# A change to a kernel

A Trainium2 kernel in raw Bass. Each change is traced through the code before it is run; then its result is given, and at the end why.

## The inputs

From the reference program:

~~~python
D_MODEL = 1024
BATCH = 1
SEQ = 512
DEPTH = 2
DEC_BATCH = 8
DEC_SEQ = 1
PAST_LEN = 2048
PAGE_SIZE = 128
EPS = 1e-6
N_SUB = 3
MACARON_W = 0.5
D_FF = 2816
HG_HEADS = 8
HG_KEY = 128
HG_VAL = 128
HG_WIDTH = HG_HEADS * HG_VAL
HG_CHUNK = 64
SSM_HEADS = 16
SSM_HEAD_DIM = 64
SSM_INNER = SSM_HEADS * SSM_HEAD_DIM
SSM_GROUPS = 4
SSM_STATE = 128
SSM_CONV = 4
SSM_CONV_CH = SSM_INNER + 2 * SSM_GROUPS * SSM_STATE
SSM_CHUNK = 64
AB_SIZES = (HG_HEADS * HG_KEY, HG_HEADS * HG_KEY, HG_WIDTH, HG_WIDTH, SSM_INNER, SSM_CONV_CH, SSM_HEADS)
AB_IN = sum(AB_SIZES)
AB_OUT = HG_WIDTH + SSM_INNER
MLA_HEADS = 16
MLA_Q_RANK = 512
MLA_KV_RANK = 256
MLA_NOPE = 128
MLA_ROPE = 64
MLA_V = 128
MLA_SCALE = (MLA_NOPE + MLA_ROPE) ** -0.5
ROPE_THETA = 10000.0
Q_BLOCK = 128
kernel_name = "hgrn2_ssd_mla_macaron_adaln_step"
F32 = jnp.float32
~~~

The reference program's inputs, by name, type and shape:

~~~text
x_prompt: float32 [1, 512, 1024]
x_sample: float32 [8, 1, 1024]
c_prompt: float32 [1, 1024]
c_sample: float32 [8, 1024]
state_hgrn: float32 [8, 8, 128, 128]
state_ssm: float32 [8, 16, 128, 64]
state_conv: float32 [8, 3, 2048]
cache_ckv: float32 [160, 128, 256]
cache_kpe: float32 [160, 128, 64]
page_table: int32 [8, 16]
ada_w: float32 [2, 1024, 9216]
ada_b: float32 [2, 9216]
norm_pre: float32 [2, 3, 1024]
norm_post: float32 [2, 3, 1024]
ffn_wg: float32 [2, 2, 1024, 2816]
ffn_wu: float32 [2, 2, 1024, 2816]
ffn_wd: float32 [2, 2, 2816, 1024]
w_in_ab: float32 [1024, 7184]
w_out_ab: float32 [2048, 1024]
hg_lb_logits: float32 [3, 1024]
hg_norm: float32 [1024]
ssm_conv_w: float32 [4, 2048]
ssm_conv_b: float32 [2048]
ssm_dt_bias: float32 [16]
ssm_a_log: float32 [16]
ssm_d: float32 [16]
ssm_norm: float32 [1024]
mla_w_dq: float32 [1024, 512]
mla_g_q: float32 [512]
mla_w_uq: float32 [512, 3072]
mla_w_dkv: float32 [1024, 320]
mla_g_kv: float32 [256]
mla_w_uk: float32 [256, 16, 128]
mla_w_uv: float32 [256, 16, 128]
mla_w_o: float32 [2048, 1024]
~~~

## The kernel

This version passes the check below. Parts that the changes do not touch are left out, as marked.

~~~python
from contextlib import ExitStack
import numpy as np
# ... lines 3 to 8 stand in the diff
AX_X = mybir.AxisListType.X
P = 128
D = 1024
DC = D // P
NP_ = 512
NB = 8
T = NP_ + NB
HT = T // 2
FC = 2816 // P
NSEQ = 1 + NB
# ... lines 19 to 21 left out
NCH = NP_ // CH
LEVELS = (64, 32, 16, 8, 4, 2, 1)
HG = 8
# ... lines 25 to 28 left out
RC = 2
ROPE = 64
# ... lines 31 to 33 left out
QR_ = 32
QUARTERS = P // QR_
PAGE_W = 4 * PAGE + 64
# ... lines 37 to 54 stand in the diff
    put("reset", np.tile((np.arange(NP_) % CH != 0), (P, 1)))
    sel = np.zeros((NB, NB, P))
    sel[np.arange(NB), np.arange(NB)] = 1
    put("sel", sel)
    sel16 = np.zeros((16, 16, P))
    sel16[np.arange(16), np.arange(16)] = 1
    put("sel16", sel16)
    put("causal", (r[:, None] <= r[None, :]).astype(np.float32))
    put("neg", np.where(r[None, :] <= r[:, None], 0.0, NEG))
    half = ROPE // 2
    inv = (10000.0 ** (-np.arange(half, dtype=np.float32) / half)).astype(np.float32)
    pos = np.concatenate([np.arange(NP_), np.full(NB, PAST)]).astype(np.float32)
    ang = (inv[:, None] * pos[None]).astype(np.float32)
    put("cos", np.tile(np.cos(ang), (4, 1)))
    put("sin", np.concatenate([-np.sin(ang), np.sin(ang)] * 2))
    perm = np.zeros((P, P))
    perm[(r // ROPE) * ROPE + (r + half) % ROPE, r] = 1
    put("perm", perm)
    put("fold", (r[:, None] % QR_ == r[None, :] % QR_).astype(np.float32))
    own = np.full((QR_, NB, NB), NEG)
    own[:, np.arange(NB), np.arange(NB)] = 0
    put("own", own)
    masks = np.zeros((P, len(LEVELS), P), np.int32)
# ... lines 78 to 84 stand in the diff
    LOADS["mod"] = 0
    n = NMOD // 3
    for layer in range(2):
        for sub in range(3):
            s = layer * 3 + sub
            if sub != 1:
                LOADS["up", s] = n
# ... lines 92 to 104 left out
            LOADS["down", s] = n
# ... lines 106 to 108 left out
def build_program(nc, A, O):
    ctx = ExitStack()
# ... lines 111 to 124 stand in the diff
        GM = sb("post_scale", [P, DC, NSEQ])
        CS = sb("silu_c", [P, DC, QR_])
        W = sb("weight_ring", [P, 2, WS * P])
        AD = sb("ada_chunks", [P, 3 * DC * P])
# ... lines 129 to 138 stand in the diff
                self.t, self.at = t, start
            def take(self, *shape, rows=P):
                n = int(np.prod(shape))
                ap = self.t[0:rows, self.at:self.at + n]
                self.at += n
                assert self.at <= self.t.shape[1], self.at
                if len(shape) == 1:
                    return ap
# ... lines 147 to 155 stand in the diff
        ar = Arena(BIG)
        OC = ar.take(16, T)
# ... lines 158 to 171 left out
        VS = ar.take(P, rows=NB)
        AT = ar.take(NCH, P)
# ... lines 174 to 180 stand in the diff
        ar = Arena(BIG, mix0)
        CW = ar.take(SG_, 4, 5)
# ... lines 183 to 209 left out
        EA = ar.take(GH, NB)
        SS = ar.take(NCH, GH, HD)
# ... lines 212 to 218 stand in the diff
        SUU = CV[:, 0:2, :]
        ar = Arena(BIG, mix0)
# ... lines 221 to 223 left out
        KPE = ar.take(T)
# ... lines 225 to 231 left out
        QR = ar.take(T)
        QP = ar.take(T)
        QN = ar.take(2, T)
# ... lines 235 to 239 left out
        SNB = ar.take(2, 4)
        SRS = ar.take(2, 4)
        SRI = ar.take(2, 4)
        ar = Arena(BIG, mla0)
# ... lines 244 to 246 left out
        PTO = ar.take(QR_, rows=NB)
        DST = ar.take(8)
        ROW = ar.take(QR_ + P, rows=1)
# ... lines 250 to 257 stand in the diff
        TABLE = sb("page_table", [1, NB * NPAGE], I32)
        stage_done = sem("stage_done")
        const_in = sem("const_in")
        wait_passed = sem("wait_passed")
        w_arrived = [sem("w_arrived0"), sem("w_arrived1")]
        w_free = sem("w_free")
        ada_arrived = sem("ada_arrived")
        mod_ready = sem("mod_ready")
        mod_sums = sem("mod_sums")
        mod_copied = sem("mod_copied")
        pre_sq = sem("pre_sq")
        sums_ready = sem("sums_ready")
        var_ready = sem("var_ready")
# ... lines 271 to 277 stand in the diff
        y_taken = sem("y_taken")
        out_stored = sem("out_stored")
        c_exp = sem("c_exp")
        N_FENCES = 32
        vec_in = sem("vec_in")
# ... lines 283 to 359 left out
        m_cks = sem("m_cks")
# ... lines 361 to 395 left out
        def fencer(eng):
            state = [0]
            def fence():
                state[0] += 1
                eng.drain().then_inc(stage_done, 1)
                eng.wait_ge(stage_done, 3 * state[0])
            return fence
        def pair(bank, cols=HT, rows=P):
            return PS[0:rows, bank:bank + 2, 0:cols]
        def two(ap):
            return ap.rearrange("p (a b) -> p a b", a=2)
        def apart(eng):
            eng.sem_inc(wait_passed, 1)
        def w_ready(pe, base, i, jj):
# ... lines 410 to 419 stand in the diff
            sp.dma_start(NPRE[:, :, :], A["norm_pre"]).then_inc(const_in, 16)
            sp.dma_start(NPOST[:, :, :], A["norm_post"]).then_inc(const_in, 16)
            sp.dma_start(TABLE[:, :], A["page_table"]).then_inc(const_in, 16)
            def load(base, i, jj, tiles, src):
                slot = (base + jj) % 2
                sp.wait_ge(w_free, i * 2 + (base + jj + 1))
                sp.dma_start(W[:, slot, 0:tiles * P], src).then_inc(w_arrived[slot], 16)
            def ffn_up(s, f):
                base = LOADS["up", s]
                with sp.Fori(0, FC // 2) as i:
                    for jj in range(2):
                        load(base, i, jj, 2 * DC, A["ffn_gu"][i * 2 + (f * FC + jj)])
            def down(s, src, tiles, first):
                base = LOADS["down", s]
                with sp.Fori(0, DC // 2) as i:
                    for jj in range(2):
                        load(base, i, jj, tiles, src[i * 2 + (first + jj)])
                        if s < 5:
                            sp.wait_ge(mod_sums, i * 2 + ((s + 1) * 8 + jj + 1))
                            sp.dma_start(AD[:, :], A["ada_w"][i * 2 + ((s + 1) * 8 + jj)]).then_inc(ada_arrived, 16)
# ... lines 440 to 442 left out
            for layer in range(2):
# ... lines 444 to 453 left out
                else:
                    base = LOADS["latent"]
# ... lines 456 to 461 left out
                    with sp.Fori(0, NB // 2) as b:
                        for bb in range(2):
                            sp.wait_ge(k_free[bb], b + 1)
                            for pg in range(NPAGE):
                                page = sp.value_load(TABLE[0:1, bass.ds(b * (2 * NPAGE) + (bb * NPAGE + pg), 1)],
                                                     min_val=0, max_val=A["pages"].shape[0] - 1)
                                sp.dma_start(PAGES[bb][pg], A["pages"][page]).then_inc(k_in[bb], 16)
# ... lines 469 to 471 left out
                ffn_up(layer * 3 + 2, layer * 2 + 1)
                down(layer * 3 + 2, A["ffn_wd"], FC, (layer * 2 + 1) * DC)
        @block.gpsimd
        def _(pool):
            pool.sem_inc(s_stored, 1)
            pool.sem_inc(st_ok, 1)
# ... lines 478 to 483 stand in the diff
                pool.dma_start(S0, A["state_hgrn"][h]).then_inc(s_loaded, 16)
                pool.wait_ge(h_s, h + 1)
# ... lines 486 to 491 left out
                pool.sem_inc(s_stored, 1)
            pool.wait_ge(stage_done, 3 * 8)
            for dst, name in ((CW, "conv_w"), (DSK, "ssm_d"), (SNW, "ssm_norm"), (DTW, "w_dt"), (SMS[:, 0:2], "ssm_small")):
                pool.dma_start(dst, A[name]).then_inc(g_in, 16)
            with pool.Fori(0, SG_) as g:
                pool.wait_ge(g_done, g + 1)
                apart(pool)
                pool.dma_start(STC, A["state_conv"][g]).then_inc(st_in, 16)
                pool.dma_start(SM0, A["state_ssm"][g]).then_inc(st_in, 16)
# ... lines 501 to 512 left out
                pool.wait_ge(st_out, g * 80 + 80)
                pool.sem_inc(st_ok, 1)
# ... lines 515 to 520 stand in the diff
            pool.wait_ge(out_stored, 32 * HG + 32)
            pool.wait_ge(stage_done, 3 * N_FENCES)
            pool.dma_start(O["y"], X[:, :, :]).then_inc(out_stored, 16)
            pool.wait_ge(out_stored, 32 * HG + 48)
        @block.tensor
        def _(pe):
            fence = fencer(pe)
            pe.sem_inc(w_free, 2)
            def product(bank, weights, moving, rows=P):
                n = len(weights)
                for k in range(n):
                    for hf in range(2):
                        last = pe.matmul(PS[0:rows, bank + hf, 0:HT], weights[k], moving[k][:, hf * HT:(hf + 1) * HT],
                                         start=(k == 0), stop=(k == n - 1))
# ... lines 535 to 540 stand in the diff
                for k in range(DC):
                    q = k % QUARTERS
                    last = pe.matmul(PS[q * QR_:(q + 1) * QR_, 4, 0:3 * P], CS[:, k, :],
                                     weights[:, k * 3 * P:(k + 1) * 3 * P], start=(k < 4), stop=(k >= 4))
                last.then_inc(mod_sums, 1)
            def mod_fold(s, i, jj):
                pe.wait_ge(mod_copied, i * 2 + (s * 8 + jj + 1))
                for c in range(3):
                    last = pe.matmul(PS[:, 5, c * NSEQ:(c + 1) * NSEQ], MS[:, c * P:(c + 1) * P],
                                     const("fold")[:, 0:NSEQ], start=True, stop=True)
                last.then_inc(mod_ready, 1)
            def modulation():
                with pe.Fori(0, NMOD // 6) as i:
                    for jj in range(2):
                        slot = w_ready(pe, LOADS["mod"], i, jj)
                        mod_sums_of(W[:, slot, :])
                        mod_fold(0, i, jj)
                fence()
            def pre_norm(s):
                pe.wait_ge(pre_sq, DC * (s + 1))
                product(0, [ONES] * DC, rows_of(Y, DC)).then_inc(sums_ready, 1)
                fence()
# ... lines 563 to 577 stand in the diff
                with pe.Fori(0, DC // 2) as i:
                    for jj in range(2):
                        slot = w_ready(pe, base, i, jj)
                        if s < 5:
                            pe.wait_ge(ada_arrived, i * 32 + (16 * (8 * s + jj + 1)))
                            mod_sums_of(AD)
                        pe.wait_ge(y_taken, i * 2 + (s * DC + jj + 1))
                        product(2 * jj, tiles(slot, 0, nk), rows_of(src, nk)).then_inc(y_ready, 1)
                        if s < 5:
                            mod_fold(s + 1, i, jj)
                fence()
            def hgrn():
                fence()
                with pe.Fori(0, HG) as h:
                    pe.wait_ge(h_done, h + 1)
                    slot = w_ready(pe, LOADS["hgrn"], h, 0)
                    product(0, tiles(slot, 0, DC), rows_of(H, DC)).then_inc(h_proj, 1)
                    product(2, tiles(slot, DC, DC), rows_of(H, DC)).then_inc(h_proj, 1)
                    slot = w_ready(pe, LOADS["hgrn"], h, 1)
                    product(4, tiles(slot, DC, DC), rows_of(H, DC)).then_inc(h_proj, 1)
# ... lines 598 to 646 left out
            def ssm():
# ... lines 648 to 656 left out
                with pe.Fori(0, SG_) as g:
                    pe.wait_ge(g_done, g + 1)
                    slot = w_ready(pe, LOADS["ssm"], g, 0)
                    for c in range(3):
                        product(2 * c, tiles(slot, c * DC, DC), rows_of(H, DC)).then_inc(g_proj, 1)
                    slot = w_ready(pe, LOADS["ssm"], g, 1)
# ... lines 663 to 718 left out
                    product(0, [ONES] * 2, rows_of(SUU, 2)).then_inc(g_ss, 1)
                fence()
            def mla():
                base = LOADS["latent"]
                for c in range(4):
                    if c % 2 == 0:
                        slot = w_ready(pe, base, 0, c // 2)
                    product(2 * c, tiles(slot, (c % 2) * DC, DC), rows_of(H, DC)).then_inc(m_proj, 1)
                slot = w_ready(pe, base, 0, 2)
                for c in range(3):
                    pe.wait_ge(m_copy, c + 2)
                    product(2 * (c + 1), tiles(slot, c * DC, DC), rows_of(H, DC)).then_inc(m_proj, 1)
                product(0, [ONES] * 4, rows_of(Y[:, 4:8, :], 4)).then_inc(m_ss, 1)
# ... lines 732 to 737 stand in the diff
                    last = pe.transpose(PS[0:NB, 4, r * P:(r + 1) * P], CKV[:, r, NP_:T], IDENT)
                last.then_inc(m_perm, 1)
                fence()
                def head_pair(i, jj):
                    n = i * 2 + jj
                    slot = w_ready(pe, LOADS["pairs"], i, jj)
                    pe.wait_ge(p_oc, n * 2 + 2)
                    for c in range(3):
                        product(2 * c, tiles(slot, 4 * ((c + 2) % 3), 4), rows_of(CQ, 4)).then_inc(p_q, 1)
                    pe.wait_ge(p_qc, n * 3 + 3)
                    product(0, [const("perm")], [QR]).then_inc(p_perm, 1)
# ... lines 749 to 791 left out
                def decode(b2, bb):
# ... lines 793 to 795 left out
                    for j in range(4):
                        for part in range(4):
                            for q in range(QUARTERS):
# ... lines 799 to 803 left out
                                else:
                                    half = part - RC
                                    pe.matmul(out[:, half * 64:half * 64 + 64], QPB[:, half, :],
                                              page[:, 4 * PAGE:4 * PAGE + 64], start=False, stop=(half == 1))
                    own = PS[0:QR_, 1, 0:NB]
# ... lines 809 to 821 left out
                    pe.matmul(PS[:, 7, 0:1], const("fold"), DST[:, 6:7], start=True, stop=True).then_inc(b_tot, 1)
# ... lines 823 to 839 left out
                for bb in range(2):
                    pe.sem_inc(k_free[bb], 1)
# ... lines 842 to 845 left out
                slot = w_ready(pe, LOADS["uv"], 0, 0)
# ... lines 847 to 852 left out
                pe.sem_inc(w_free, 1)
                slot = w_ready(pe, LOADS["uv"], 0, 1)
                for hh in range(8):
                    for k in range(RC):
                        last = pe.matmul(PS[:, 1, hh * NB:(hh + 1) * NB], W[:, slot, (k * 8 + hh) * P:(k * 8 + hh + 1) * P],
                                         OL[:, k, 8 + hh, :], start=(k == 0), stop=(k == RC - 1))
                last.then_inc(u_o, 1)
# ... lines 860 to 866 stand in the diff
                pre_norm(s)
                if s == 1:
                    hgrn()
                    ssm()
                    down(s, OC, 16)
                elif s == 4:
# ... lines 873 to 880 stand in the diff
            fence = fencer(act)
            def root(q):
                act.wait_ge(var_ready, q)
                act.activation(R[:, :], R[:, :], ACT.Sqrt).then_inc(root_ready, 1)
            def pre_norm(s):
# ... lines 886 to 910 stand in the diff
                fence()
            def hgrn():
# ... lines 913 to 915 left out
                with act.Fori(0, HG) as h:
                    for n, dst in enumerate((E1, E2, E3)):
                        act.wait_ge(h_proj, h * 4 + (n + 1))
                        if n == 1:
                            act.sem_inc(w_free, 1)
                        act.activation(two(dst), pair(2 * n), ACT.Exp, scale=-1.0).then_inc(h_exp, 1)
                    act.wait_ge(h_proj, h * 4 + 4)
                    act.sem_inc(w_free, 1)
                    act.activation(VV.rearrange("p a b -> p (a b)"), PS[:, 6, :], ACT.Copy)
                    act.activation(VS, PS[0:NB, 7, 0:P], ACT.Copy).then_inc(h_v, 1)
# ... lines 926 to 935 left out
                    act.activation(KDT.rearrange("p a b -> p (a b)"), PS[:, 4, :], ACT.Copy).then_inc(h_kdt, 1)
                    act.wait_ge(h_o, h * 2 + 2)
                    act.activation(SQO[:, 0:NP_], PS[:, 6, :], ACT.Square)
                    act.activation(SQO[:, NP_:T], PS[:, 7, 0:NB], ACT.Square).then_inc(h_sq, 1)
# ... lines 940 to 942 left out
                    act.activation(R[:, :], R[:, :], ACT.Exp, scale=-0.5).then_inc(h_r, 1)
                fence()
            def ssm():
# ... lines 946 to 956 left out
                with act.Fori(0, SG_) as g:
# ... lines 958 to 964 left out
                    act.activation(EV.rearrange("p a b -> p (a b)"), CV.rearrange("p a b -> p (a b)"), ACT.Exp,
                                   scale=-1.0).then_inc(g_cexp, 1)
# ... lines 967 to 994 left out
            def mla():
# ... lines 996 to 1014 left out
                with act.Fori(0, MH // 4) as i:
                    for jj in range(2):
                        n = i * 2 + jj
                        for c in range(3):
                            act.wait_ge(p_q, n * 3 + (c + 1))
                            dst = QR if c == 0 else QN[:, c - 1, :]
                            act.activation(two(dst), pair(2 * c), ACT.Copy).then_inc(p_qc, 1)
                        act.wait_ge(p_v, n + 1)
                        act.activation(VT.rearrange("p a b c -> p (a b c)").rearrange("p (a b) -> p a b", a=2),
                                       PS[:, 6:8, :], ACT.Copy).then_inc(p_vc, 1)
                        act.wait_ge(p_k, n + 1)
                        act.sem_inc(w_free, 1)
                        act.activation(KN, PS[:, 4:6, :], ACT.Copy).then_inc(p_kc, 1)
                        for hh in range(2):
                            for qb in range(4):
                                nk = (qb + 1) * P
                                act.wait_ge(p_mx, n * 8 + (hh * 4 + qb + 1))
                                act.activation(PR[:, hh, qb, 0:nk], PS[:, 4 * hh + qb, 0:nk], ACT.Exp,
                                               bias=SNB[:, hh, qb:qb + 1], scale=SCALE,
                                               accum_out=SRS[:, hh, qb:qb + 1]).then_inc(p_pr, 1)
                        for hh in range(2):
# ... lines 1036 to 1043 left out
                            act.activation(OC[:, n * 2 + hh, 0:NP_], PS[:, 4 * hh, :], ACT.Copy).then_inc(p_oc, 1)
                fence()
                with act.Fori(0, NB // 2) as b2:
                    for bb in range(2):
                        b = b2 * 2 + bb
                        act.wait_ge(b_mx, b + 1)
                        act.activation(PD.rearrange("p a b -> p (a b)"), PS[:, 0, :], ACT.Exp, bias=DST[:, 3:4],
                                       scale=SCALE, accum_out=DST[:, 4:5])
# ... lines 1052 to 1056 left out
                        act.activation(PTO, PS[0:NB, 5, 0:QR_], ACT.Copy).then_inc(b_ptc, 1)
                        act.wait_ge(b_o, b + 1)
                        act.sem_inc(k_free[bb], 1)
                fence()
                act.wait_ge(u_o, 2)
                for n in range(2):
# ... lines 1063 to 1069 stand in the diff
            for s in range(6):
                pre_norm(s)
                if s == 1:
                    hgrn()
                    ssm()
# ... lines 1075 to 1082 stand in the diff
            fence = fencer(dve)
            tt, ts, stt = dve.tensor_tensor, dve.tensor_scalar, dve.scalar_tensor_tensor
# ... lines 1085 to 1090 stand in the diff
            def bcast(ap, axis, n):
                ap = ap.unsqueeze(axis)
# ... lines 1093 to 1110 stand in the diff
                dve.wait_ge(root_ready, q)
                dve.reciprocal(R[:, :], R[:, :])
                dve.drain()
            def pre_norm(s):
                ts(AM[:, :, :], MOD[:, DC:2 * DC, :], 1.0, None, ALU.add)
                ts(GM[:, :, :], MOD[:, 2 * DC:3 * DC, :], 1.0 if s % 3 == 1 else 0.5, None, ALU.mult)
# ... lines 1117 to 1129 stand in the diff
                tt(Y[:, :, NP_:T], Y[:, :, NP_:T], GM[:, :, 1:NSEQ], ALU.mult)
                for c in range(DC):
                    stt(Y[:, c, 0:NP_], Y[:, c, 0:NP_], GM[:, c, 0:1], R[:, 0:NP_], ALU.mult, ALU.mult)
                dve.drain()
                tt(Y[:, :, NP_:T], Y[:, :, NP_:T], bcast(R[:, NP_:T], 1, DC), ALU.mult)
                for c in range(DC):
                    tt(X[:, c, 0:NP_], X[:, c, 0:NP_], Y[:, c, 0:NP_], ALU.add)
# ... lines 1137 to 1148 stand in the diff
                dve.drain()
# ... lines 1150 to 1156 stand in the diff
                dve.drain()
                tt(LB, LB, bcast(LMX, 1, 3), ALU.subtract).then_inc(lb_exp, 1)
                dve.wait_ge(lb_exp, 2)
                tt(LMX, LB[:, 0, :], LB[:, 1, :], ALU.add)
                dve.drain()
                tt(LMX, LMX, LB[:, 2, :], ALU.add)
# ... lines 1163 to 1169 left out
                with dve.Fori(0, HG) as h:
# ... lines 1171 to 1180 left out
                    ts(FG, E2R, HP[:, 1:2], HP[:, 0:1], ALU.mult, ALU.add).then_inc(h_f, 1)
# ... lines 1182 to 1188 left out
                    dve.tensor_tensor_scan(BB, const("reset"), EB, 0.0, ALU.mult, ALU.add)
                    dve.drain().then_inc(h_d, 1)
                    B4 = BB.rearrange("p (a b) -> p a b", b=CH)
                    tt(KD.rearrange("p (a b) -> p a b", b=CH), B4[:, :, CH - 1:CH].to_broadcast([P, NCH, CH]), B4,
                       ALU.subtract).then_inc(h_d, 1)
                    for n, m in enumerate(LEVELS):
# ... lines 1195 to 1198 left out
                        tt(d[:, :, 0, :], ref, b[:, :, 0, :], ALU.subtract).then_inc(h_d, 1)
# ... lines 1200 to 1218 left out
                    ident = bcast(IDENT, 1, NCH)
                    for n in range(1 + len(LEVELS)):
                        dve.wait_ge(h_p, h * 8 + (n + 1))
                        src = PS[:, n % 4, :].rearrange("p (a b) -> p a b", a=NCH)
# ... lines 1223 to 1248 left out
            def ssm():
# ... lines 1250 to 1265 left out
                dve.tensor_tensor_scan(LA[:, 0:NP_], const("reset", 16), DTV[:, 0:NP_], 0.0, ALU.mult, ALU.add)
# ... lines 1267 to 1270 left out
                with dve.Fori(0, SG_) as g:
# ... lines 1272 to 1277 left out
                    dve.tensor_copy(SELG.rearrange("p a b -> p (a b)"), const("sel16", 16)[:, bass.ds(g * (GH * P), GH * P)])
# ... lines 1279 to 1356 left out
                    ts(two(R[:, :]), pair(0), 1.0 / (2 * P), EPS, ALU.mult, ALU.add).then_inc(g_var, 1)
# ... lines 1358 to 1363 left out
            def mla():
                dve.wait_ge(m_ss, 1)
                ts(two(R[:, :]), pair(0), 1.0 / (4 * P), EPS, ALU.mult, ALU.add).then_inc(m_var, 1)
# ... lines 1367 to 1373 stand in the diff
                dve.wait_ge(m_ss, 2)
                ts(two(R[:, :]), pair(0), 1.0 / (RC * P), EPS, ALU.mult, ALU.add).then_inc(m_var, 1)
                dve.wait_ge(m_root, 2)
                dve.reciprocal(R[:, :], R[:, :])
# ... lines 1378 to 1418 left out
                with dve.Fori(0, NB) as b:
# ... lines 1420 to 1433 left out
                    ts(ROW[:, QR_:QR_ + P].rearrange("p (a b) -> p a b", a=QUARTERS),
                       bcast(ROW[:, 0:QR_], 1, QUARTERS), -SCALE, None, ALU.mult).then_inc(b_m, 1)
# ... lines 1436 to 1438 left out
                    tt(DST[:, 6:7], DST[:, 4:5], DST[:, 5:6], ALU.add).then_inc(b_sum, 1)
# ... lines 1440 to 1449 left out
            def rotate(dst):
                bank = 2 if dst is KPE else 0
                tt(two(TMP), pair(bank), two(const("sin")), ALU.mult)
# ... lines 1453 to 1459 stand in the diff
            tt(CS[:, :, 0:NSEQ], CR, CE, ALU.mult).then_inc(c_exp, 1)
            modulation(0)
            for s in range(6):
                pre_norm(s)
                if s == 1:
                    hgrn()
                    ssm()
# ... lines 1467 to 1477 stand in the diff
def _lay_out(v):
# ... lines 1479 to 1485 stand in the diff
    out["ada_w"] = v["ada_w"].reshape(2, DC, P, 24, 3 * P).transpose(0, 3, 2, 1, 4).reshape(48, P, 3 * DC * P)
    out["ada_b"] = v["ada_b"].reshape(6, NMOD, P).transpose(2, 0, 1)
    out["norm_pre"] = v["norm_pre"].reshape(6, DC, P).transpose(2, 0, 1)
    out["norm_post"] = v["norm_post"].reshape(6, DC, P).transpose(2, 0, 1)
    g, u = (v[n].reshape(4, DC, P, FC, P).transpose(0, 3, 2, 1, 4).reshape(4 * FC, P, DC * P)
# ... lines 1491 to 1494 left out
    q, f, i, gate = (_tiled(w[:, n * 1024:(n + 1) * 1024], DC, HG) for n in range(4))
# ... lines 1496 to 1545 left out
def kernel(**inputs):
# ... lines 1547 to 1551 left out
    A = {n: nc.dram_tensor(f"in_{n}", a.shape, _mybir.dt.from_np(a.dtype), kind="ExternalInput").ap()
# ... lines 1553 to 1560 left out
    def rows(a):
# ... lines 1562 to 1571 left out
~~~

## The check

Each version is built for the chip and then run in the instruction-level simulator with its race detector on. The run must end, and the outputs must be finite and agree with the reference within bounds. A version can fail by a data race, a semaphore race, a deadlock, NaN or inf, wrong values, a read of memory that it has not written, or a refusal by the build. The simulator fills memory that was never written with NaN and refuses most reads of bytes that still belong to an earlier tile.

## Change 1, to the kernel above

~~~diff
--- before.py
+++ after.py
@@ -3,6 +3,8 @@
 import concourse.bass as bass
 from concourse import mybir
 F32 = mybir.dt.float32
+F32R = mybir.dt.float32r
+BF16 = mybir.dt.bfloat16
 I32 = mybir.dt.int32
 ALU = mybir.AluOpType
 ACT = mybir.ActivationFunctionType
@@ -37,18 +39,21 @@
 SCALE = float((128 + 64) ** -0.5)
 NEG = -1e30
 _COLS = {}
-_at = 0
-for _name, _n in (("ident", P), ("ones", P), ("reset", NP_), ("sel", NB * P), ("sel16", 16 * P), ("causal", P),
-                  ("neg", P), ("cos", T), ("sin", T), ("perm", P), ("own", NB * NB),
-                  ("fold", P)):
-    _COLS[_name] = (_at, _at + _n)
-    _at += _n
-N_CONST = _at
+_WIDTH = []
+for _table, _entries in enumerate((
+        (("ident", P), ("ones", P), ("fold", P)),
+        (("reset", NP_), ("sel", NB * P), ("sel16", 16 * P), ("causal", P), ("neg", P), ("cos", T), ("sin", T),
+         ("perm", P), ("own", NB * NB)))):
+    _at = 0
+    for _name, _n in _entries:
+        _COLS[_name] = (_table, _at, _at + _n)
+        _at += _n
+    _WIDTH.append(_at)
 def constants():
-    t = np.zeros((P, N_CONST), np.float32)
+    tables = [np.zeros((P, n), np.float32) for n in _WIDTH]
     def put(name, a):
-        a0, a1 = _COLS[name]
-        t[:a.shape[0], a0:a1] = a.reshape(a.shape[0], a1 - a0)
+        t, a0, a1 = _COLS[name]
+        tables[t][:a.shape[0], a0:a1] = a.reshape(a.shape[0], a1 - a0)
     r = np.arange(P)
     put("ident", np.eye(P))
     put("ones", np.ones((P, P)))
@@ -78,7 +83,7 @@
     s, u = r[:, None], r[None, :]
     for n, m in enumerate(LEVELS):
         masks[:, n] = (s // (2 * m) == u // (2 * m)) & ((s // m) % 2 == 0) & ((u // m) % 2 == 1)
-    return t, masks
+    return tables[0], tables[1], masks
 WS = 24
 LOADS = {}
 def _plan():
@@ -111,14 +116,20 @@
     with ctx:
         def sb(name, shape, dt=F32):
             return ctx.enter_context(nc.sbuf_tensor(name, shape, dt))
+        def shared(name, width, *layouts):
+            seen = []
+            for layout in layouts:
+                with ExitStack() as inner:
+                    seen.append([inner.enter_context(nc.sbuf_tensor(n, shape, dt)) for n, shape, dt in layout])
+            return [sb(name, [P, width])] + seen
         def sem(name):
             return ctx.enter_context(nc.semaphore(name))
         PS = ctx.enter_context(nc.psum_tensor("PS", [P, 8, 512], F32))
-        CT = sb("consts", [P, N_CONST])
-        MSK = sb("level_masks", [P, len(LEVELS), P], I32)
+        CT = sb("consts", [P, _WIDTH[0]])
         X = sb("residual", [P, DC, T])
-        H = sb("hidden", [P, DC, T])
-        Y = sb("sub_out", [P, DC, T])
+        H, (HB, HL) = shared("hidden", DC * T, [("hid_bf", [P, DC, T], BF16), ("hid_rest", [P, DC, T], BF16)])
+        Y, (HH,) = shared("sub_out", DC * T, [("hid_hi", [P, DC, T], F32R)])
+        H, Y = (t[:, :].rearrange("p (a b) -> p a b", a=DC) for t in (H, Y))
         R = sb("inv_rms", [P, T])
         MOD = sb("modulation", [P, NMOD, NSEQ])
         AM = sb("pre_scale", [P, DC, NSEQ])
@@ -129,10 +140,18 @@
         ADB = sb("ada_bias", [P, 6, NMOD])
         NPRE = sb("norm_pre", [P, 6, DC])
         NPOST = sb("norm_post", [P, 6, DC])
-        BIG = sb("arena", [P, 23600])
+        PARTS, (WH, WB, WL_, SILU), (CT2, MSK) = shared(
+            "weight_parts", _WIDTH[1] + len(LEVELS) * P,
+            [("w_hi", [P, 2, DC * P], F32R), ("w_bf", [P, 2, DC * P], BF16), ("w_rest", [P, 2, DC * P], BF16),
+             ("gate", [P, 2, T], F32)],
+            [("mixer_consts", [P, _WIDTH[1]], F32), ("level_masks", [P, len(LEVELS), P], I32)])
+        BIG, (GH_, GB, GL, MST) = shared(
+            "arena", 23600,
+            [("gu_hi", [P, FC, T], F32R), ("gu_bf", [P, FC, T], BF16), ("gu_rest", [P, FC, T], BF16),
+             ("mod_space", [P, 3 * P + 2 * DC * NSEQ], F32)])
         def const(name, rows=P):
-            a0, a1 = _COLS[name]
-            return CT[0:rows, a0:a1]
+            table, a0, a1 = _COLS[name]
+            return (CT, CT2)[table][0:rows, a0:a1]
         IDENT, ONES = const("ident"), const("ones")
         class Arena:
             def __init__(self, t, start=0):
@@ -147,9 +166,8 @@
                 names = "abcd"[:len(shape)]
                 return ap.rearrange(f"p ({' '.join(names)}) -> p {' '.join(names)}",
                                     **{k: v for k, v in zip(names, shape)})
-        ar = Arena(BIG)
-        GU = ar.take(FC, T)
-        SILU = ar.take(2, T)
+        NORMED = Arena(BIG).take(DC, T)
+        ar = Arena(MST)
         MS = ar.take(3 * P)
         CR = ar.take(DC, NSEQ)
         CE = ar.take(DC, NSEQ)
@@ -174,7 +192,7 @@
         ST = ar.take(NCH, P)
         SQO = ar.take(T)
         RH = ar.take(T)
-        yar = Arena(Y[:].rearrange("p a b -> p (a b)"))
+        yar = Arena(Y.rearrange("p a b -> p (a b)"))
         DL = yar.take(len(LEVELS), NP_)
         S0 = ar.take(NB, P)
         VK = ar.take(NB, P)
@@ -212,7 +230,7 @@
         ssm_e = ar.at
         EV = ar.take(4, T)
         SEG = EV[:, :, 0:NP_]
-        yar = Arena(Y[:].rearrange("p a b -> p (a b)"))
+        yar = Arena(Y.rearrange("p a b -> p (a b)"))
         SM0 = yar.take(NB, GH, HD)
         CEX = yar.take(GH, NP_)
         YV = GZ
@@ -250,8 +268,8 @@
         PD = ar.take(4, PAGE)
         PDO = ar.take(NB, rows=QR_)
         OP = ar.take(RC * P)
-        har = Arena(H[:].rearrange("p a b -> p (a b)"))
-        yar = Arena(Y[:].rearrange("p a b -> p (a b)"))
+        har = Arena(H.rearrange("p a b -> p (a b)"))
+        yar = Arena(Y.rearrange("p a b -> p (a b)"))
         PAGES = [[ar.take(PAGE_W) for _ in range(NPAGE)],
                  [har.take(PAGE_W) for _ in range(7)] + [yar.take(PAGE_W) for _ in range(7)]
                  + [ar.take(PAGE_W) for _ in range(2)]]
@@ -271,7 +289,9 @@
         root_ready = sem("root_ready")
         xr_ready = sem("xr_ready")
         hid_ready = sem("hid_ready")
-        gu_ready = sem("gu_ready")
+        w_hi_ready = sem("w_hi_ready")
+        w_rest_ready = sem("w_rest_ready")
+        part_done = sem("part_done")
         silu_ready = sem("silu_ready")
         gu_taken = sem("gu_taken")
         y_ready = sem("y_ready")
@@ -410,10 +430,35 @@
             slot = (base + jj) % 2
             pe.wait_ge(w_arrived[slot], i * 16 + 16 * ((base + jj) // 2 + 1))
             return slot
+        UP_G, DOWN_G = 2, -(-FC // DC)
+        FFN_G = FC * UP_G + DC * DOWN_G
+        def group(f, down, i, jj, j):
+            per = DOWN_G if down else UP_G
+            fixed = f * FFN_G + (FC * UP_G if down else 0) + jj * per + j
+            return i * (2 * per) + fixed if not isinstance(i, int) else 2 * per * i + fixed, fixed % 2
+        def tiles_in(down, j):
+            return min(DC, FC - j * DC) if down else DC
+        def staggered(eng, down, cut, finish, begin=None):
+            loads, groups = (DC, DOWN_G) if down else (FC, UP_G)
+            def step(i, jj, more):
+                if begin:
+                    begin(i, jj)
+                for j in range(2, groups):
+                    cut(i, jj, j)
+                if more:
+                    for j in range(2):
+                        cut(i, jj + 1, j)
+                finish(i, jj)
+            for j in range(2):
+                cut(0, 0, j)
+            with eng.Fori(0, loads // 2 - 1) as i:
+                for jj in range(2):
+                    step(i, jj, True)
+            for jj in range(2):
+                step(loads // 2 - 1, jj, jj == 0)
         @block.sync
         def _(sp):
             sp.dma_start(CT[:, :], A["const"]).then_inc(const_in, 16)
-            sp.dma_start(MSK[:, :, :], A["masks"]).then_inc(const_in, 16)
             sp.dma_start(X[:, :, :], A["x"]).then_inc(const_in, 16)
             sp.dma_start(CR, A["c"]).then_inc(const_in, 16)
             sp.dma_start(ADB[:, :, :], A["ada_b"]).then_inc(const_in, 16)
@@ -478,6 +523,8 @@
             pool.wait_ge(stage_done, 3 * 5)
             pool.dma_start(LB, A["lb_logits"]).then_inc(vec_in, 16)
             pool.dma_start(HVEC[:, 2, :], A["hg_norm"]).then_inc(vec_in, 16)
+            pool.dma_start(CT2[:, :], A["mixer_const"]).then_inc(vec_in, 16)
+            pool.dma_start(MSK[:, :, :], A["masks"]).then_inc(vec_in, 16)
             with pool.Fori(0, HG) as h:
                 pool.wait_ge(h_done, h + 1)
                 apart(pool)
@@ -515,6 +562,7 @@
             pool.wait_ge(stage_done, 3 * 21)
             pool.dma_start(GQ, A["mla_gq"]).then_inc(m_cks, 16)
             pool.dma_start(GKV, A["mla_gkv"]).then_inc(m_cks, 16)
+            pool.dma_start(CT2[:, :], A["mixer_const"]).then_inc(m_cks, 16)
             pool.wait_ge(m_norm, 3)
             pool.dma_start(O["ckv"], CKV).then_inc(out_stored, 16)
             pool.dma_start(O["kpe"], KPE[0:ROPE, :]).then_inc(out_stored, 16)
@@ -535,6 +583,17 @@
                 return last
             def tiles(slot, first, n):
                 return [W[:, slot, (first + k) * P:(first + k + 1) * P] for k in range(n)]
+            def product_of_parts(bank, buf, n, first, hi, bf, rest, start, stop):
+                for k in range(n):
+                    cols = slice(k * P, (k + 1) * P)
+                    for hf in range(2):
+                        out = PS[:, bank + hf, 0:HT]
+                        half = slice(hf * HT, (hf + 1) * HT)
+                        pe.matmul(out, WH[:, buf, cols], hi[:, first + k, half], start=start and k == 0, stop=False)
+                        pe.matmul(out, WB[:, buf, cols], rest[:, first + k, half], start=False, stop=False)
+                        last = pe.matmul(out, WL_[:, buf, cols], bf[:, first + k, half], start=False,
+                                         stop=stop and k == n - 1)
+                return last
             def rows_of(buf, n):
                 return [buf[:, k, :] for k in range(n)]
             def mod_sums_of(weights):
@@ -563,15 +622,30 @@
             def post_norm(s):
                 product(0, [ONES] * DC, rows_of(H, DC)).then_inc(sums_ready, 1)
                 fence()
-            def ffn_up(s, n):
-                base = LOADS["up", s]
+            def ffn_up(f):
                 with pe.Fori(0, FC // 2) as i:
                     for jj in range(2):
-                        slot = w_ready(pe, base, i, jj)
-                        pe.wait_ge(gu_taken, i * 2 + (n * FC + jj + 1))
-                        product(4 * jj, tiles(slot, 0, DC), rows_of(H, DC))
-                        last = product(4 * jj + 2, tiles(slot, DC, DC), rows_of(H, DC))
-                        last.then_inc(gu_ready, 1)
+                        pe.wait_ge(gu_taken, i * 2 + (f * FC + jj + 1))
+                        for j in range(UP_G):
+                            g, buf = group(f, False, i, jj, j)
+                            pe.wait_ge(w_rest_ready, g + 1)
+                            product_of_parts(4 * jj + 2 * j, buf, DC, 0, HH, HB, HL, True, True)\
+                                .then_inc(part_done, 1)
+                fence()
+            def ffn_down(s, f):
+                with pe.Fori(0, DC // 2) as i:
+                    for jj in range(2):
+                        if s < 5:
+                            pe.wait_ge(ada_arrived, i * 32 + (16 * (8 * s + jj + 1)))
+                            mod_sums_of(AD)
+                        pe.wait_ge(y_taken, i * 2 + (s * DC + jj + 1))
+                        for j in range(DOWN_G):
+                            g, buf = group(f, True, i, jj, j)
+                            pe.wait_ge(w_rest_ready, g + 1)
+                            product_of_parts(2 * jj, buf, tiles_in(True, j), j * DC, GH_, GB, GL, j == 0,
+                                             j == DOWN_G - 1).then_inc(part_done, 1)
+                        if s < 5:
+                            mod_fold(s + 1, i, jj)
                 fence()
             def down(s, src, nk):
                 base = LOADS["down", s]
@@ -732,6 +806,7 @@
                 pe.wait_ge(m_copy, 7)
                 pe.wait_ge(m_var, 1)
                 product(0, [ONES] * 2, rows_of(QN, 2)).then_inc(m_ss, 1)
+                pe.wait_ge(m_cks, 48)
                 product(2, [const("perm")], [QR]).then_inc(m_perm, 1)
                 pe.wait_ge(m_norm, 2)
                 for r in range(RC):
@@ -860,7 +935,7 @@
                 pe.wait_ge(u_o, 2)
                 pe.sem_inc(w_free, 1)
                 fence()
-            pe.wait_ge(const_in, 128)
+            pe.wait_ge(const_in, 112)
             pe.wait_ge(c_exp, 2)
             modulation()
             for s in range(6):
@@ -873,8 +948,9 @@
                     mla()
                     down(s, OC, 16)
                 else:
-                    ffn_up(s, (0, None, 1, 2, None, 3)[s])
-                    down(s, GU, FC)
+                    f = (0, None, 1, 2, None, 3)[s]
+                    ffn_up(f)
+                    ffn_down(s, f)
                 post_norm(s)
         @block.scalar
         def _(act):
@@ -886,25 +962,44 @@
                 for c in range(DC):
                     act.activation(Y[:, c, :], X[:, c, :], ACT.Square).then_inc(pre_sq, 1)
                 root(2 * s + 1)
+                dst = H if s % 3 == 1 else NORMED
                 for c in range(DC):
                     act.wait_ge(xr_ready, s * DC + c + 1)
-                    act.activation(H[:, c, 0:NP_], H[:, c, 0:NP_], ACT.Identity, bias=MOD[:, c, 0:1],
-                                   scale=AM[:, c, 0:1])
+                    act.activation(dst[:, c, 0:NP_], dst[:, c, 0:NP_], ACT.Identity, bias=MOD[:, c, 0:1],
+                                   scale=AM[:, c, 0:1]).then_inc(hid_ready, 1)
                 fence()
             def post_norm(s):
                 root(2 * s + 2)
                 fence()
-            def ffn_up(n):
-                with act.Fori(0, FC // 2) as i:
-                    for jj in range(2):
-                        act.wait_ge(gu_ready, i * 2 + (n * FC + jj + 1))
-                        act.sem_inc(w_free, 1)
-                        act.activation(two(SILU[:, jj, :]), pair(4 * jj), ACT.Silu).then_inc(silu_ready, 1)
+            def ffn_cut(f, down, base):
+                def cut(i, jj, j):
+                    slot = (base + jj) % 2
+                    if j == 0:
+                        w_ready(act, base, i, jj)
+                    g, buf = group(f, down, i, jj, j)
+                    n = tiles_in(down, j) * P
+                    src = W[:, slot, j * DC * P:j * DC * P + n]
+                    act.wait_ge(part_done, g + 1)
+                    act.activation(WB[:, buf, 0:n], src, ACT.Copy)
+                    act.activation(WH[:, buf, 0:n], src, ACT.Copy).then_inc(w_hi_ready, 1)
+                return cut
+            def ffn_up(s, f):
+                def finish(i, jj):
+                    act.wait_ge(part_done, group(f, False, i, jj, UP_G - 1)[0] + 3)
+                    act.activation(two(SILU[:, jj, :]), pair(4 * jj), ACT.Silu).then_inc(silu_ready, 1)
+                staggered(act, False, ffn_cut(f, False, LOADS["up", s]), finish)
+                fence()
+            def ffn_down(s, f):
+                def finish(i, jj):
+                    act.wait_ge(part_done, group(f, True, i, jj, DOWN_G - 1)[0] + 3)
+                    act.activation(two(Y[:, i * 2 + jj, :]), pair(2 * jj), ACT.Copy)
+                    act.activation(two(H[:, i * 2 + jj, :]), pair(2 * jj), ACT.Square).then_inc(y_taken, 1)
+                staggered(act, True, ffn_cut(f, True, LOADS["down", s]), finish)
                 fence()
             def down(s):
                 with act.Fori(0, DC // 2) as i:
                     for jj in range(2):
-                        act.wait_ge(y_ready, i * 2 + (s * DC + jj + 1))
+                        act.wait_ge(y_ready, i * 2 + (s // 3 * DC + jj + 1))
                         act.sem_inc(w_free, 1)
                         act.activation(two(Y[:, i * 2 + jj, :]), pair(2 * jj), ACT.Copy)
                         act.activation(two(H[:, i * 2 + jj, :]), pair(2 * jj), ACT.Square).then_inc(y_taken, 1)
@@ -1063,7 +1158,7 @@
                     act.activation(OC[:, 8 * n:8 * n + 8, NP_:T],
                                    PS[:, n, 0:8 * NB].rearrange("p (a b) -> p a b", a=8), ACT.Copy)
                 fence()
-            act.wait_ge(const_in, 128)
+            act.wait_ge(const_in, 112)
             act.activation(CE.rearrange("p a b -> p (a b)"), CR.rearrange("p a b -> p (a b)"),
                            ACT.Exp, scale=-1.0).then_inc(c_exp, 1)
             fence()
@@ -1075,8 +1170,11 @@
                 elif s == 4:
                     mla()
                 else:
-                    ffn_up((0, None, 1, 2, None, 3)[s])
-                down(s)
+                    f = (0, None, 1, 2, None, 3)[s]
+                    ffn_up(s, f)
+                    ffn_down(s, f)
+                if s % 3 == 1:
+                    down(s)
                 post_norm(s)
         @block.vector
         def _(dve):
@@ -1085,6 +1183,7 @@
             dve.sem_inc(mod_sums, 1)
             dve.sem_inc(gu_taken, 2)
             dve.sem_inc(y_taken, 2)
+            dve.sem_inc(part_done, 2)
             dve.sem_inc(p_oc, 2)
             dve.sem_inc(h_done, 1)
             dve.sem_inc(h_ptk, 4)
@@ -1093,18 +1192,33 @@
                 shape = list(ap.shape)
                 shape[axis] = n
                 return ap.to_broadcast(shape)
+            def mod_copy(s, i, jj):
+                dve.wait_ge(mod_sums, i * 2 + (s * 8 + jj + 2))
+                if s == 0:
+                    dve.sem_inc(w_free, 1)
+                dve.tensor_copy(MS, PS[:, 4, 0:3 * P]).then_inc(mod_copied, 1)
+            def mod_bias(s, i, jj):
+                dve.wait_ge(mod_ready, i * 2 + (s * 8 + jj + 1))
+                start = i * 6 + 3 * jj
+                tt(MOD[:, bass.ds(start, 3), :], PS[:, 5, 0:3 * NSEQ].rearrange("p (a b) -> p a b", a=3),
+                   bcast(ADB[:, s, bass.ds(start, 3)], 2, NSEQ), ALU.add)
             def modulation(s):
                 with dve.Fori(0, NMOD // 6) as i:
                     for jj in range(2):
-                        dve.wait_ge(mod_sums, i * 2 + (s * 8 + jj + 2))
-                        if s == 0:
-                            dve.sem_inc(w_free, 1)
-                        dve.tensor_copy(MS, PS[:, 4, 0:3 * P]).then_inc(mod_copied, 1)
-                        dve.wait_ge(mod_ready, i * 2 + (s * 8 + jj + 1))
-                        tt(MOD[:, bass.ds(i * 6 + 3 * jj, 3), :],
-                           PS[:, 5, 0:3 * NSEQ].rearrange("p (a b) -> p a b", a=3),
-                           bcast(ADB[:, s, bass.ds(i * 6 + 3 * jj, 3)], 2, NSEQ), ALU.add)
-                fence()
+                        mod_copy(s, i, jj)
+                        mod_bias(s, i, jj)
+                fence()
+            def ffn_cut(f, down, base):
+                def cut(i, jj, j):
+                    slot = (base + jj) % 2
+                    g, buf = group(f, down, i, jj, j)
+                    n = tiles_in(down, j) * P
+                    dve.wait_ge(w_hi_ready, g + 1)
+                    tt(WL_[:, buf, 0:n], W[:, slot, j * DC * P:j * DC * P + n], WH[:, buf, 0:n].bitcast(F32),
+                       ALU.subtract).then_inc(w_rest_ready, 1)
+                    if j == (DOWN_G if down else UP_G) - 1:
+                        dve.drain().then_inc(w_free, 1)
+                return cut
             def inv_rms(q, width):
                 dve.wait_ge(sums_ready, q)
                 ts(two(R[:, :]), pair(0), 1.0 / width, EPS, ALU.mult, ALU.add).then_inc(var_ready, 1)
@@ -1117,13 +1231,22 @@
                 dve.drain()
                 tt(AM[:, :, :], AM[:, :, :], bcast(NPRE[:, s, :], 2, NSEQ), ALU.mult)
                 tt(GM[:, :, :], GM[:, :, :], bcast(NPOST[:, s, :], 2, NSEQ), ALU.mult)
+                dst = H if s % 3 == 1 else NORMED
                 inv_rms(2 * s + 1, D)
                 for c in range(DC):
-                    tt(H[:, c, :], X[:, c, :], R[:, :], ALU.mult).then_inc(xr_ready, 1)
-                dve.drain()
-                tt(H[:, :, NP_:T], H[:, :, NP_:T], AM[:, :, 1:NSEQ], ALU.mult)
-                dve.drain()
-                tt(H[:, :, NP_:T], H[:, :, NP_:T], MOD[:, 0:DC, 1:NSEQ], ALU.add)
+                    tt(dst[:, c, :], X[:, c, :], R[:, :], ALU.mult).then_inc(xr_ready, 1)
+                dve.drain()
+                tt(dst[:, :, NP_:T], dst[:, :, NP_:T], AM[:, :, 1:NSEQ], ALU.mult)
+                dve.drain()
+                tt(dst[:, :, NP_:T], dst[:, :, NP_:T], MOD[:, 0:DC, 1:NSEQ], ALU.add)
+                if s % 3 != 1:
+                    dve.drain()
+                    for c in range(DC):
+                        dve.wait_ge(hid_ready, s * DC + c + 1)
+                        dve.tensor_copy(HH[:, c, :], NORMED[:, c, :])
+                        dve.tensor_copy(HB[:, c, :], NORMED[:, c, :])
+                    dve.drain()
+                    tt(HL[:, :, :], NORMED, HH[:, :, :].bitcast(F32), ALU.subtract)
                 fence()
             def post_norm(s):
                 inv_rms(2 * s + 2, D)
@@ -1137,12 +1260,27 @@
                 dve.drain()
                 tt(X[:, :, NP_:T], X[:, :, NP_:T], Y[:, :, NP_:T], ALU.add)
                 fence()
-            def ffn_up(n):
-                with dve.Fori(0, FC // 2) as i:
-                    for jj in range(2):
-                        dve.wait_ge(silu_ready, i * 2 + (n * FC + jj + 1))
-                        tt(two(GU[:, i * 2 + jj, :]), pair(4 * jj + 2), two(SILU[:, jj, :]),
-                           ALU.mult).then_inc(gu_taken, 1)
+            def ffn_up(s, f):
+                def finish(i, jj):
+                    n = i * 2 + jj
+                    dve.wait_ge(silu_ready, n + (f * FC + 1))
+                    gu = SILU[:, jj, :]
+                    tt(two(gu), pair(4 * jj + 2), two(gu), ALU.mult).then_inc(gu_taken, 1)
+                    dve.drain()
+                    dve.tensor_copy(GB[:, n, :], gu)
+                    dve.tensor_copy(GH_[:, n, :], gu)
+                    dve.drain()
+                    tt(GL[:, n, :], gu, GH_[:, n, :].bitcast(F32), ALU.subtract)
+                staggered(dve, False, ffn_cut(f, False, LOADS["up", s]), finish)
+                fence()
+            def ffn_down(s, f):
+                def begin(i, jj):
+                    if s < 5:
+                        mod_copy(s + 1, i, jj)
+                def finish(i, jj):
+                    if s < 5:
+                        mod_bias(s + 1, i, jj)
+                staggered(dve, True, ffn_cut(f, True, LOADS["down", s]), finish, begin)
                 fence()
             def sigmoid(e):
                 ts(e, e, 1.0, None, ALU.add)
@@ -1150,7 +1288,7 @@
                 dve.reciprocal(e, e)
                 dve.drain()
             def hgrn():
-                dve.wait_ge(vec_in, 32)
+                dve.wait_ge(vec_in, 64)
                 tt(LMX, LB[:, 0, :], LB[:, 1, :], ALU.max)
                 dve.drain()
                 tt(LMX, LMX, LB[:, 2, :], ALU.max)
@@ -1367,7 +1505,7 @@
                 dve.wait_ge(m_root, 1)
                 dve.reciprocal(R[:, :], R[:, :])
                 dve.drain()
-                dve.wait_ge(m_cks, 32)
+                dve.wait_ge(m_cks, 48)
                 for c in range(4):
                     stt(CQ[:, c, :], CQ[:, c, :], GQ[:, c:c + 1], R[:, :], ALU.mult, ALU.mult)
                 dve.drain().then_inc(m_norm, 1)
@@ -1453,7 +1591,7 @@
                 tt(dst, QR, const("cos"), ALU.mult)
                 dve.drain()
                 return tt(dst, dst, TMP, ALU.add)
-            dve.wait_ge(const_in, 128)
+            dve.wait_ge(const_in, 112)
             dve.wait_ge(c_exp, 1)
             dve.memset(CS[:, :, :], 0.0)
             sigmoid(CE)
@@ -1467,11 +1605,11 @@
                 elif s == 4:
                     mla()
                 else:
-                    ffn_up((0, None, 1, 2, None, 3)[s])
-                if s < 5:
+                    f = (0, None, 1, 2, None, 3)[s]
+                    ffn_up(s, f)
+                    ffn_down(s, f)
+                if s % 3 == 1:
                     modulation(s + 1)
-                else:
-                    fence()
                 post_norm(s)
 def _tiled(w, k, n):
     return w.reshape(k, P, n, P).transpose(2, 1, 0, 3)
@@ -1479,7 +1617,7 @@
     cat = np.concatenate
     c = np.ascontiguousarray
     out = {}
-    out["const"], out["masks"] = constants()
+    out["const"], out["mixer_const"], out["masks"] = constants()
     x = cat([v["x_prompt"][0], v["x_sample"][:, 0]])
     out["x"] = x.T.reshape(DC, P, T).transpose(1, 0, 2)
     out["c"] = cat([v["c_prompt"], v["c_sample"]]).T.reshape(DC, P, NSEQ).transpose(1, 0, 2)
~~~

### Trace

1. The diff in order.
- Dtypes F32R and BF16. Constants split into CT (ident, ones, fold) and CT2 (the rest); the masks follow CT2.
- `shared` aliases buffers: HB/HL on H, HH on Y, WH/WB/WL_/SILU against CT2/MSK, GH_/GB/GL/MST on BIG.
- NORMED sits at BIG word 0; MS, CR and CE move to MST.
- Semaphores `w_hi_ready`, `w_rest_ready`, `part_done` are added; `gu_ready` goes.
- `staggered`, `group`, `product_of_parts`, `ffn_cut` and `ffn_down` are added on PE, ACT and DVE.
- `const_in` 128→112, `vec_in` 32→64, `m_cks` 32→48; `y_ready` counts by `s // 3`; DVE modulation is split in two.

2. Space. `_WIDTH[0]`=384; `_WIDTH[1]`=512+1024+2048+128+128+520+520+128+64=5072. Before: 5456·4+3584=25408 bytes. After: 1536+(5072+896)·4=25408. No growth. Layout fit: WH 8192 + WB 4096 + WL_ 4096 + gate 4160 = 20544, under 23872. Arena: 45760+22880+22880+2112=93632, under 94400. HB+HL=16640=DC·T·4. MST: 384+72+72=528 words, exactly its width.

3. Start-up counts. SP issues CT, X, CR, ADB, NPRE, NPOST, TABLE: 7·16=112, as waited. `vec_in`: LB, HVEC, CT2, MSK = 64. `m_cks`: GQ, GKV, CT2 = 48.

4. Does the CT2 load land on live weight parts? Fences per engine: initial 1, then s=0 pre, up, down, post reach 5. The new PE, ACT and DVE each keep four for an FFN sub-step, and DVE keeps one in `modulation(s + 1)` for s=1 and 4. The pool's `3 * 5` therefore follows all s=0 use of WH and SILU. Counting back from 32: s=5 takes 4, s=4 takes 7 (pre, four in mla, down, post), so 21 is the end of s=3. Both loads are ordered after the parts' last readers. Readers: DVE waits `vec_in` before hgrn's fence, with which PE's `hgrn` begins; in mla PE waits `m_cks` 48 before `perm`, DVE before cos/sin.

5. `part_done` and buffers. FFN_G=22·2+8·3=68, even; buf=`fixed % 2`, and `i * (2 * per)` is even, so buf is the parity of g. The initial value is 2. ACT waits g+1, so group g−2 is done: for g=0 the value 2 suffices, g=2 needs 3, g=67 needs 68. `finish` waits g+3, meaning group g done. DVE's initial increment precedes its `w_rest_ready`, which PE needs before its first increment, so the two incrementers are ordered.

6. Can a part be overwritten while read? ACT's WH copy waits for PE's group g−2; that PE group waited `w_rest_ready`, so DVE's subtraction of WH is done too. DVE's WL_ write waits `w_hi_ready` g+1, which follows the same `part_done`. PE reaches WB and WH through ACT→DVE→PE. W itself: DVE's `drain().then_inc(w_free, 1)` follows its read and, through `w_hi_ready`, ACT's reads. That is one increment per load, as SP expects.

7. Staggered indices. In the loop at jj=1 the cut uses `jj + 1`=2: slot (base+2)%2, arrival i·16+16((base+2)//2+1), group i·4+4+j for up: the next trip's load. The last pair passes i=10 (up) or 3 (down) as an int; `more` is false at jj=1, so no load 22 or 8 is cut. Down, j=2: tiles_in=min(8,22−16)=6; W columns 2048..2815, moving rows 16..21.

8. Does the order hang? Up, load l: DVE does cut(l+1), finish(l). Cut(l+1) needs PE groups of l, which need only cut(l) and `gu_taken` l+1, met by finish(l−2) given the initial 2. Down, load 0: DVE cuts j=0,1, then `mod_copy` waits for PE's `mod_sums_of(AD)`, which needs only AD. Cut j=2 needs group 0. Cut(1,0) and (1,1) need groups 1 and 2, all before PE's `mod_fold`, whose `mod_copied` is already given. SP's AD(1) waits for `mod_sums` of load 0. Load 2 waits `y_taken` for finish(0), which ACT reaches after cut(1,1). No cycle.

9. PSUM. Up: banks 0–3 for jj=0, 4–7 for jj=1. Down: 0–1, 2–3; modulation 4 and 5. Bank 5 is rewritten only after the next `mod_copied`, issued after `mod_bias` on DVE. Bank 4 is rewritten after `mod_fold`, itself behind `mod_copied`. In `product_of_parts` only the WH matmul at k=0 carries start, each half in its own bank; the Trainium skill's PSUM page makes a clear cover the whole bank, and no other group is open there.

10. SILU. `gu_taken` fires on the multiply, yet GB, GH_ and GL still read `gu` afterwards. Can ACT's Silu for load l+2 overwrite it? That Silu waits for PE's groups of l+2, which need DVE's cut(l+2), issued after finish(l) on DVE. The skill calls the VectorE queue strict FIFO, and the chain DVE→PE→ACT closes the suspicion.

11. Aliases in pre_norm. HH overwrites Y's squares: DVE has passed `sums_ready`, so PE has read them. HB/HL overwrite H, last read before post_norm's fence. `hid_ready` rises 8 per s in every sub-step, matching `s * DC + c + 1`. The tail columns are drained before the copies; HL follows a drain. GH_ overwrites NORMED only after the fence. `ffn_down`'s Y and H writes follow ffn_up's fence.

12. Other counts. `y_ready` rises only in s=1 and 4: offsets 0 and 8. `y_taken` still rises 8 per s. Arithmetic: WH·HH + WB·HL + WL_·HB drops only second-order terms. All operands are SBUF into PSUM; the DVE multiply has one PSUM input.

13. GB and GL now cover words 11440–22880, once free of FFN writes. Might a pool store still read there, from ssm at s=2 or CKV/KPE at s=5? The ssm store sources, most arena addresses and any closing `st_ok` or `out_stored` wait on DVE are in lines left out. SM0 lies in Y, which `down` rewrites at once, and the old GU reached word 11440, so the earlier schedule had similar overlaps. The printed lines show no conflict.

14. Weighing: counts, parities, fences and aliases agree. The riskiest printed access is ACT's rewrite of SILU, closed by `pe.wait_ge(w_rest_ready, g + 1)`. The residual doubt is step 13, plus the use of handles whose allocation has been released. The forecast is a pass.

Verdict before the run: it passes the check (chance of passing: 69 in 100).

### Result

The version passed the check.

## Why change 1 passed

A near version deadlocked:

~~~text
DeadlockException: Deadlock detected!
simulate(): machine quiescent with 6 timeline(s) still parked — deadlock:
  Core 0: PE waits for SP, SP waits for ACT, ACT waits for PE.
  The program has branches, so an instruction said to be still to come may never run.
  Core 0: PE is stuck at I-8956 (FusedRegOps, just before kernel.py:602): w_arrived0 (Sem103) is 512 and must be >= 528. SP I-224 (DMACopy, kernel.py:471) adds 16 on each pass of its loop, and SP is stuck in that loop at I-8795; 11 more instructions would add to it.
[cut]
~~~

From that version to this one:

~~~diff
--- before.py
+++ after.py
@@ -1000,5 +1000,5 @@
                 with act.Fori(0, DC // 2) as i:
                     for jj in range(2):
-                        act.wait_ge(y_ready, i * 2 + (s * DC + jj + 1))
+                        act.wait_ge(y_ready, i * 2 + (s // 3 * DC + jj + 1))
                         act.sem_inc(w_free, 1)
                         act.activation(two(Y[:, i * 2 + jj, :]), pair(2 * jj), ACT.Copy)
~~~

`y_ready` is where it could most easily have broken. The change moves the FFN sub-steps to `ffn_down`, which signals through `part_done`. Only `down`, now run at s=1 and s=4, still increments `y_ready`, eight times each. The passing line counts that: `s // 3 * DC` gives offsets 0 and 8.

The near version kept `s * DC`. At s=1 ACT's first wait there is for 9, while `y_ready` is 0. PE can run two loads, because `y_taken` is 2 at the start plus 8 from s=0, or 10. `y_ready` then stops at 2. ACT never reaches `act.sem_inc(w_free, 1)`, SP cannot refill the ring, and PE waits for load 2. The message shows this ring: `w_arrived0` is 512 and must be 528, one load short; PE waits for SP, SP for ACT, ACT for PE. The printed part does not name the semaphore that ACT is parked on, but the one line that differs is its wait on `y_ready`.

The rule is in the code: a wait's offset must equal the increments made by earlier phases. `y_taken` keeps `s * DC`, since both `ffn_down` and `down` increment it. The other new counts agree too: `const_in` 7·16=112, `vec_in` 64, `m_cks` 48, and `part_done` starts at 2 against waits of g+1 and g+3. No chip run is shown.

The trace in hindsight. Step 12 decided it: "`y_ready` rises only in s=1 and 4: offsets 0 and 8", with `y_taken` still rising 8 per s. The near version's message bears that out.

Step 13 is false in "words 11440–22880, once free of FFN writes": the old arena put SILU at 11440–12480 and MS at 12480–12864, both written during FFN sub-steps. Its open doubt, pool stores still reading there, rested on left-out lines; the simulator's pass settles it for this run, as it does step 14's doubt about released handles. Step 4's four fences in mla lean partly on left-out lines.

To carry over. When a change takes some phases off a shared counting semaphore, recount every wait on it by the phases that still increment it, and check separately the paired semaphore that all phases still raise.
